# A change to a kernel

A Trainium2 kernel in raw Bass. Each change is traced through the code before it is run; then its result is given, and at the end why.

## The inputs

From the reference program:

~~~python
D_MODEL = 1024
BATCH = 1
SEQ = 128
DEPTH = 2
DEC_BATCH = 1
DEC_SEQ = 1024
PAST_LEN = 128
GRID_W = 64
MIXER_ORDER = ('rglru', 'pool')
N_MIXERS = len(MIXER_ORDER)
D_RNN = D_MODEL
N_LRU_BLOCKS = 4
LRU_BLOCK = D_RNN // N_LRU_BLOCKS
CONV_W = 4
CONV_LEFT = 2
LRU_C = 8.0
POOL_WINDOWS = (2, 4, 8, 16)
N_POOL_GROUPS = len(POOL_WINDOWS)
POOL_GROUP = D_MODEL // N_POOL_GROUPS
D_FF = -(-8 * D_MODEL // (3 * 256)) * 256
N_MOD = 6
EPS = 1e-6
POS_THETA = 10000.0
kernel_name = 'hybrid_rglru_pool_diffusion_step'
_drawn_inputs = setup_inputs
def setup_inputs(seed: int = 0) -> dict:
    key = jax.random.key(seed)
    ks = iter(jax.random.split(key, 48))
    d = D_MODEL
    def nrm(shape, scale):
        return jax.random.normal(next(ks), shape, jnp.float32) * scale
    def gain(shape):
        return 1.0 + nrm(shape, 0.05)
    def lru_lambda():
        u = jax.random.uniform(next(ks), (2, D_RNN), jnp.float32, 0.9, 0.999)
        a0 = u ** (1.0 / LRU_C)
        return jnp.log(a0) - jnp.log1p(-a0)
    inp = {}
    inp['x_prompt'] = nrm((BATCH, SEQ, d), 1.0)
    inp['x_sample'] = nrm((DEC_BATCH, DEC_SEQ, d), 1.0)
    inp['state_l0_rglru'] = nrm((DEC_BATCH, 2, D_RNN), 0.5)
    inp['c'] = nrm((DEC_BATCH, d), 1.0)
    inp['c_ctx'] = nrm((d,), 1.0)
    inp['l0_mod_w'] = nrm((d, N_MOD * d), 0.5 * d ** -0.5)
    inp['l0_mod_b'] = nrm((N_MOD * d,), 0.01)
    inp['l0_mix_pre_g'] = gain((d,))
    inp['l0_mix_post_g'] = gain((d,))
    inp['l0_w_in'] = nrm((d, 2 * D_RNN), d ** -0.5)
    inp['l0_conv_w'] = nrm((CONV_W, D_RNN), CONV_W ** -0.5)
    inp['l0_conv_b'] = nrm((D_RNN,), 0.01)
    inp['l0_gate_a_w'] = nrm((2, N_LRU_BLOCKS, LRU_BLOCK, LRU_BLOCK), LRU_BLOCK ** -0.5)
    inp['l0_gate_a_b'] = nrm((2, D_RNN), 0.01)
    inp['l0_gate_x_w'] = nrm((2, N_LRU_BLOCKS, LRU_BLOCK, LRU_BLOCK), LRU_BLOCK ** -0.5)
    inp['l0_gate_x_b'] = nrm((2, D_RNN), 0.01)
    inp['l0_lambda'] = lru_lambda()
    inp['l0_w_out'] = nrm((D_RNN, d), D_RNN ** -0.5)
    inp['l0_ffn_pre_g'] = gain((d,))
    inp['l0_ffn_post_g'] = gain((d,))
    inp['l0_ffn_w_in'] = nrm((d, 2 * D_FF), d ** -0.5)
    inp['l0_ffn_w_out'] = nrm((D_FF, d), D_FF ** -0.5)
    inp['l1_mod_w'] = nrm((d, N_MOD * d), 0.5 * d ** -0.5)
    inp['l1_mod_b'] = nrm((N_MOD * d,), 0.01)
    inp['l1_mix_pre_g'] = gain((d,))
    inp['l1_mix_post_g'] = gain((d,))
    inp['l1_pool_w'] = nrm((N_POOL_GROUPS, POOL_GROUP, POOL_GROUP), POOL_GROUP ** -0.5)
    inp['l1_pool_b'] = nrm((d,), 0.01)
    inp['l1_pool_scale'] = gain((d,))
    inp['l1_ffn_pre_g'] = gain((d,))
    inp['l1_ffn_post_g'] = gain((d,))
    inp['l1_ffn_w_in'] = nrm((d, 2 * D_FF), d ** -0.5)
    inp['l1_ffn_w_out'] = nrm((D_FF, d), D_FF ** -0.5)
    return inp
def setup_inputs(seed=0):
    import zlib
    import numpy as np
    out = dict(_drawn_inputs(seed))
    spreads = {}
    factors = {'state_l0_rglru': 8.0,
     'l0_mix_post_g': 4.17,
     'l0_gate_a_b': 36.849,
     'l0_gate_x_b': 8.0,
     'l0_ffn_pre_g': 3.031,
     'l0_ffn_post_g': 3.997,
     'l1_mod_b': 4.097,
     'l1_mix_pre_g': 4.377,
     'l1_mix_post_g': 4.257,
     'l1_pool_b': 35.158,
     'l1_pool_scale': 3.825,
     'l1_ffn_pre_g': 3.297,
     'l1_ffn_post_g': 4.248}
    for name, (base, spread) in spreads.items():
        noise = np.random.default_rng([zlib.crc32(name.encode()), seed]).standard_normal(out[name].shape)
        drawn = base * np.exp(spread * noise) if base else spread * noise
        out[name] = __import__('jax').numpy.asarray(drawn.astype(out[name].dtype))
    for name, factor in factors.items():
        out[name] = (out[name] * factor).astype(out[name].dtype)
    return out
~~~

## The kernel

This version passes the check below. Parts that the changes do not touch are left out, as marked.

~~~python
from contextlib import ExitStack
import numpy as np
import concourse.bass as bass
from concourse import mybir
F32 = mybir.dt.float32
F32R = mybir.dt.float32r
ALU = mybir.AluOpType
ACT = mybir.ActivationFunctionType
P = 128
D = 1024
KT = D // P
CTX = 128
LAT = 1024
T = CTX + LAT
NG = 3
GT = T // NG
# ... lines 17 to 19 left out
NLB = 4
GRID_W = 64
GRID_H = LAT // GRID_W
WINDOWS = (2, 4, 8, 16)
EPS = 1e-6
GC = 2048
# ... lines 26 to 28 left out
EVEN = tuple((g * GT, (g + 1) * GT) for g in range(NG))
SRC = 3 * PAD + GT
CP, LP = 2, CTX + 5
RL = T + 8
CTX_C, LAT_C = 1, 0
V_C, V_CCTX, V_CONVW, V_CONVB, V_BA, V_BX, V_LAM, V_STATE, V_POOLB = 0, 8, 16, 48, 56, 72, 88, 104, 120
V_GAIN, V_PSCALE = 128, 192
V_MODB = 200
NV = 296
# ... lines 38 to 44 stand in the diff
STAGED = 6
X_AHEAD = 6
MOD_TURNS = [2, 6, 3, 7, 0, 4, 1, 5]
FIRST_PARTS = MOD_TURNS[0::2]
STAGE_SLOT = [1, 2, 0, 3, 4, 5]
ROW_BANKS = [(7, 2 * P)] + [(i % 2, 0) for i in range(FIRST_MODS - 1)]
TURN_BANKS = (7, 2, 3, 7)
# ... lines 52 to 64 left out
STEPS = [[(0, (0, 1)), (0, (2,))] + together(range(1, NB - TURN)) + snake(list(range(NB - TURN, NB))),
# ... lines 66 to 82 left out
def stream_order():
    def mods(layer, m0, m1):
        return [("mod", layer, m) for m in range(m0, m1)]
    order = mods(0, STAGED, FIRST_MODS)
    for item in MIX_PHASES:
        order.append(item)
        order += mods(0, *MODS_BEHIND.get(item, (0, 0)))
    order += [("w_out", 0)] + mods(0, 17, 18) + [("w_out", 1), ("w_out", 2), ("w_out", 3)] + mods(0, 18, 20)
    order += [("w_out", 4), ("w_out", 5)]
    for layer in range(2):
        for s in range(len(STEPS[layer])):
# ... lines 94 to 96 left out
                order.append(("pool", POOL_AFTER[layer, s]))
            order += [("mod", of, m) for of, m in STEP_MODS.get((layer, s), [])]
    return order
# ... lines 100 to 106 stand in the diff
WEIGHT = {item: w for w, item in enumerate(i for i in STREAM if i[0] != "mod")}
MOD = {item: STAGED + m for m, item in enumerate(i for i in STREAM if i[0] == "mod")}
MOD.update({("mod", 0, m): m for m in range(STAGED)})
def landed_values():
    count, out = [0, 0], []
    for q, item in enumerate(STREAM):
        count[q % 2] += 64 if item[0] == "gates" else 16
        out.append(count[q % 2])
    return out
LANDED = landed_values()
FILLS = {(0, 0): [("rec", 2, 0, 0), ("rec", 2, 0, 1)],
         (0, 1): [("rec", 2, 0, 2), ("rec", 2, 1, 0)],
         (1, 0): [("rec", 2, 1, 1), ("rec", 2, 1, 2)],
         (1, 1): [("rec", 3, 0, g) for g in range(NG)],
         (2, 0): [("rec", 3, 1, g) for g in range(NG)],
         (2, 1): [("branch", 0, 0, 0), ("branch", 0, 0, 1)],
         (3, 0): [("branch", 0, 0, 2), ("branch", 0, 1, 0)],
         (3, 1): [("branch", 0, 1, 1), ("branch", 0, 1, 2)]}
def gate_units(n, j):
    return [("gates", n, j, d, x, g) for d, xs in ((0, (0, 1)), (1, (1, 0))) for x in xs for g in range(NG)]
def mixer_units():
    units = [("rec", n, j, g) for n in range(2) for g in range(NG) for j in range(2)]
# ... lines 129 to 135 stand in the diff
UNIT_END = {}
# ... lines 137 to 142 stand in the diff
        banks.append(p % 8 if p < UNIT["branch", 1, 0, 0] else p % 6)
        free.append(last.get(banks[p], 0))
        last[banks[p]] = p + 1
    return banks, free
P_BANK, P_FREE = unit_banks()
UNITS_ON = [max(p + 1 for p in range(P_TOTAL) if P_BANK[p] == b) for b in range(8)]
# ... lines 149 to 151 left out
def product_order():
    pairs, outs, order, n = {}, {}, [], O_FFN0
    for layer in range(2):
        for s, (b, groups) in enumerate(STEPS[layer]):
            for g in groups:
                for j in range(HB):
                    pairs[layer, s, g, j] = len(pairs)
                    order.append(("pair", pairs[layer, s, g, j]))
# ... lines 160 to 174 left out
def out_banks():
    banks = {n: n % 6 for n in range(O_FFN0)}
    banks |= {OUT["pool", g, m]: POOL_BANKS[m] for g in range(NG) for m in range(KT)}
    for layer in range(2):
        last = len(STEPS[layer]) - 1
# ... lines 180 to 188 left out
OUT_BANK = out_banks()
# ... lines 190 to 223 left out
def written_before(layer, s, g):
    before = step_before(layer, s, g)
# ... lines 226 to 248 left out
    for _, chain in heads:
# ... lines 250 to 261 left out
    for _ in pieces:
# ... lines 263 to 282 left out
def feed_forward_work():
# ... lines 284 to 294 left out
    for layer in range(2):
        for s in range(len(STEPS[layer])):
# ... lines 297 to 318 left out
            for w in next_granules(layer, s):
# ... lines 320 to 327 left out
                else:
                    before = [v for v in next_granules(layer, s)[:i] if v in ON_POOL]
# ... lines 330 to 498 left out
        for _ in SCALED_BEHIND.get(m, []):
# ... lines 500 to 513 left out
LAST_SPLITS = [WEIGHT[kind, 1, len(STEPS[1]) - 1] for kind in ("gate", "up", "down")]
LATE_UP = 16.0
def halves():
    places, late = {}, []
    for layer in range(2):
        for s, (b, groups) in enumerate(STEPS[layer]):
# ... lines 520 to 523 left out
            elif later and later[0] in LAST_SPLITS:
                for w, g in zip(later, groups):
                    places[w] = [(g, 3), (g, 5)]
            elif later and len(groups) == 1 and (layer, s) != (0, 0):
                places[later[1]] = [(groups[-1], 5), (groups[-1], 7)]
# ... lines 529 to 535 stand in the diff
    at = [(nc.sbuf_base + 31) // 32 * 32]
    def place(name, shape, dt, offset):
        return nc.alloc_sbuf_tensor_at(name, shape, dt, offset=offset)
    def region(nbytes):
        here = at[0]
        at[0] += (nbytes + 31) // 32 * 32
        return here
    r_raw = region(2 * GC * 4)
    raw = place("raw", [P, 2, GC], F32, r_raw)
    w_hi = place("w_hi", [P, 3, GC], F32R, at[0])
    mod_stage = place("mod_stage", [P, STAGED, GC], F32, region(3 * GC * 4))
    w_lo = place("w_lo", [P, 3, GC], F32R, region(3 * GC * 4))
    r_hi = region(KT * T * 4)
    r_lo = region(KT * T * 4)
# ... lines 550 to 554 left out
    r_y = region(6 * T * 4 + 2 * RL * 4)
# ... lines 556 to 560 left out
    rec = place("rec", [P, 2, RL], F32, r_y + 6 * T * 4)
# ... lines 562 to 572 left out
    mod_rows = place("mod_rows", [P, FIRST_MODS, 2 * P], F32, r_z + 4 * D)
# ... lines 574 to 582 left out
    states_t = place("states_t", [16, P], F32, r_z + 6 * T * 4)
    acc = place("acc", [P, 2, GU], F32, r_z + 7 * T * 4 - 2 * GU * 4)
    assert 4 * SRC * 4 + (NG - 1) * KT * 2 * PAD * 4 <= 7 * T * 4 - 2 * HB * T * 4 - 4 * GU * 4
    const = place("const", [P, NC], F32, region(NC * 4))
# ... lines 587 to 592 stand in the diff
    var = place("var", [P, NG, 4], F32, region(NG * 4 * 4))
    eps = place("eps", [P, 1], F32, region(4))
    states = place("states", [P, 16], F32, region(16 * 4))
    assert at[0] <= nc.sbuf_usable_end, at[0] - nc.sbuf_usable_end
    ident = const[:, C_ID:C_ID + P]
    neg_rate, half_rate = lam[:, 4, :], lam[:, 5, :]
    with ctx:
        bank = [ctx.enter_context(nc.psum_tensor(f"bank{i}", [P, 512], F32)) for i in range(8)]
        NORM_BANK, MOD_BANK, T_BANK = 6, 7, 7
        def sem(name):
            return ctx.enter_context(nc.semaphore(name))
        raw_landed = [sem("raw_landed0"), sem("raw_landed1")]
# ... lines 605 to 607 left out
        pads_ready = sem("pads_ready")
        x_landed = [sem(f"x_landed{t}") for t in range(T // P)]
        rows_turned = sem("rows_turned")
        vec_ready = sem("vec_ready")
# ... lines 612 to 617 stand in the diff
        mod_landed = [sem(f"mod_landed{m}") for m in range(STAGED)]
        mod_step, mod_summed, mod_done = sem("mod_step"), sem("mod_summed"), sem("mod_done")
        lam_exp = sem("lam_exp")
        lam_abs = sem("lam_abs")
        rate_ready = sem("rate_ready")
        p_ready = sem("p_ready")
        p_freed = sem("p_freed")
# ... lines 625 to 684 left out
        def released(w):
            item = next(i for i, n in WEIGHT.items() if n == w)
            if item[0] in ("rec", "branch", "gates"):
                return p_ready, UNIT_END[item]
            if item[0] == "w_out":
                g = max(g for g in range(NG) if item[1] in WOUT_TURNS[g])
                return out_ready, O_WOUT + KT * g + 2 * WOUT_TURNS[g].index(item[1]) + 2
            if item[0] == "pool":
                return out_ready, OUT["pool", item[1], KT - 1] + 1
            if item[0] in ("gate", "up"):
                return pair_ready, step_end(item[1], last_own(*item[1:]))[0]
            return out_ready, step_end(item[1], last_own(*item[1:]))[1]
        def slot(w):
            return w % 3
# ... lines 699 to 724 left out
        def _(sp):
            def source(item):
# ... lines 727 to 730 left out
                if kind in ("rec", "branch"):
                    c0 = (D if kind == "rec" else 0) + 2 * P * item[1]
# ... lines 733 to 743 left out
            def load(q):
                s = q % 2
                if q >= 2:
                    before = STREAM[q - 2]
# ... lines 748 to 754 stand in the diff
                        sp.wait_ge(*ready(WEIGHT[before]))
                item = STREAM[q]
                if item[0] == "gates":
                    n = item[1]
                    dst = raw[:, s, :].rearrange("p (x d k e) -> p x d k e", x=2, d=2, k=2)
                    for x, name in enumerate(("l0_gate_a_w", "l0_gate_x_w")):
                        for d in range(2):
                            sp.dma_start(dst[:, x, d], a[name][d, n].rearrange("(k p) e -> p k e", p=P)
                                         ).then_inc(raw_landed[s], 16)
                    return
                src = source(item)
                if item[0] == "pool":
                    dst = raw[:, s, :].rearrange("p (g k e) -> p g k e", g=4, k=2)
                elif item[0] == "down":
                    dst = raw[:, s, :].rearrange("p (k n) -> p k n", k=2)
                else:
                    dst = raw[:, s, :].rearrange("p (k n) -> p k n", k=KT)
                sp.dma_start(dst, src).then_inc(raw_landed[s], 16)
# ... lines 773 to 775 left out
            for t in range(T // P):
                src = a["x_prompt"][0] if t == 0 else a["x_sample"][0, (t - 1) * P:t * P, :]
                sp.dma_start(x_stage[:, t, :], src).then_inc(x_landed[t], 16)
                if t == 0:
                    sp.dma_start(pos[:, :], consts[:, NC:NC + NPOS]).then_inc(pos_landed, 16)
                if t == 2:
                    for stage_of, row, src in STAGE_ROWS(a):
                        if stage_of == 1:
                            sp.dma_start(stage[row:row + src.shape[0], 1, :], src).then_inc(stage_landed[1], 16)
                if t == X_AHEAD:
                    load_mod(MOD_TURNS[0])
            for s in range(3):
                sp.wait_ge(stage_landed[s], 16 * STAGE_DMAS[s])
# ... lines 789 to 794 left out
            while q < len(STREAM):
# ... lines 796 to 798 left out
                if item == ("w_out", 2):
                    sp.wait_ge(states_out, 1)
                    sp.dma_start(outs[2].rearrange("b s (k p) -> (b s k) p", p=P), states_t[:, :]
                                 ).then_inc(states_stored, 16)
            for n in range(12, 18):
                sp.wait_ge(last_done, n - 11)
                sp.dma_start(y_rows(n), last_stage[:, n - 12, :]).then_inc(last_stored, 16)
                if n >= 15:
                    sp.wait_ge(t_freed, n - 5)
                    sp.dma_start(y_rows(n - 6), y_stage[:, n % 3, :]).then_inc(y_stored[n % 3], 16)
            for i in range(3):
                sp.wait_ge(y_stored[i], 16 * 4)
            sp.wait_ge(last_stored, 16 * 6)
            sp.wait_ge(states_stored, 16)
        @block.tensor
        def _(pe):
            def parts(w, x):
                return (w[0], x[0]), (w[0], x[1]), (w[1], x[0])
            def product(out, weights, moving, ks, between={}, start=True, stop=True):
                last = None
                steps = [(k, part) for k in ks for part in range(3)]
                for n, (k, part) in enumerate(steps):
# ... lines 821 to 824 left out
                    last = pe.matmul(out, w, x, start=start and n == 0, stop=stop and n == len(steps) - 1)
# ... lines 826 to 830 left out
            def columns(w_slot, c, tile=None, kt=KT):
                def get(k):
                    v = [t[:, w_slot, :].rearrange("p (k n) -> p k n", k=kt) for t in (w_hi, w_lo)]
                    return [t[:, k, c * P:(c + 1) * P] for t in v]
# ... lines 835 to 837 left out
            def row_product(out, m):
                if m < STAGED:
                    pe.wait_ge(mod_landed[m], 16)
                    src = mod_stage[:, STAGE_SLOT[m], :]
                else:
                    q = Q["mod", 0, m]
                    pe.wait_ge(raw_landed[q % 2], LANDED[q])
                    src = raw[:, q % 2, :]
                for k in range(KT):
                    last = pe.matmul(out, cond[:, k, :], src[:, k * 2 * P:(k + 1) * 2 * P], start=k == 0, stop=k == KT - 1)
                return last
            def mod_row(i):
                b, c0 = ROW_BANKS[i]
                row_product(bank[b][0:2, c0:c0 + 2 * P], MOD_TURNS[i]).then_inc(rows_ready, 1)
            def turn_row(i):
                m = MOD_TURNS[i]
                pe.wait_ge(rows_copied, i + 1)
                for c in range(2):
                    col = 4 * m + 2 * c
                    last = pe.transpose(bank[TURN_BANKS[i // 2]][:, col:col + 2], mod_rows[0:2, m, c * P:(c + 1) * P], const[0:2, 0:2])
                last.then_inc(mod_done, 1)
            def mod_fold(m):
                item = next(x for x, n in MOD.items() if n == m)
                pe.wait_ge(mod_summed, 2 * (m - FIRST_SUM + 1))
                for j in range(2):
                    for c in range(2):
                        col = P * item[1] + 4 * item[2] + 2 * j + c
                        last = pe.matmul(bank[MOD_BANK][:, col:col + 1], mod_sums(m)[:, c, j * P:(j + 1) * P],
                                         ones[:, 0:1], start=True, stop=True)
                last.then_inc(mod_done, 1)
            sums, spreads, held = [0] * NG, [0] * NG, {}
            def norm_sum(g):
# ... lines 870 to 889 left out
                for c, (start, _) in enumerate(norm_tiles(t1 - t0)):
                    for half in halves:
                        last = pe.matmul(bank[b][:, c:c + 1], acc[:, half, start:start + P], ones[:, 0:1],
                                         start=half == halves[0], stop=half == halves[-1])
                last.then_inc(sum_ready[g], 1)
                sums[g] += 1
            def norm_spread(g):
# ... lines 897 to 899 left out
                for c, (start, new) in enumerate(norm_tiles(t1 - t0)):
                    last = pe.matmul(bank[norm_bank(g, n)][:, SPREAD_AT + new:SPREAD_AT + start + P],
                                     var[:, g, c:c + 1].to_broadcast([P, P]), ident[:, new - start:P],
                                     start=True, stop=True)
                last.then_inc(spread_ready[g], 1)
# ... lines 905 to 911 left out
            def turn_x(t):
                pe.wait_ge(x_landed[t], 16)
                for half in range(2):
                    b = out_bank(2 * t + half)
                    for c in range(4):
                        k = 4 * half + c
                        last = pe.transpose(b[:, c * P:(c + 1) * P], x_stage[:, t, k * P:(k + 1) * P], ident)
                    last.then_inc(out_ready, 1)
# ... lines 920 to 930 left out
            pe.wait_ge(cond_ready, 1)
# ... lines 932 to 956 left out
            def unit(u, between={}):
                kind, n, j = u[:3]
                p, g = UNIT[u], u[-1]
# ... lines 960 to 972 stand in the diff
                if kind == "gates":
                    d, x = u[3:5]
                    c = (x * 2 + d) * 2
                    product(bank[P_BANK[p]][:, 0:GT],
                            lambda k: [t[:, slot(w), (c + k) * 2 * P + j * P:(c + k) * 2 * P + (j + 1) * P]
                                       for t in (w_hi, w_lo)],
                            moving_of(u_hi, u_lo, EVEN[g]), range(2)).then_inc(p_ready, 1)
                else:
                    product(bank[P_BANK[p]][:, 0:GT], columns(slot(w), j), moving_of(mv_hi, mv_lo, EVEN[g]), range(KT),
                            between).then_inc(p_ready, 1)
            def first_units():
                w = WEIGHT["rec", 0]
# ... lines 985 to 987 left out
                for ks in (tiles[:6], tiles[6:]):
                    for u in UNITS[:2]:
                        p, j = UNIT[u], u[2]
                        last = product(bank[P_BANK[p]][:, 0:GT], columns(slot(w), j), moving_of(mv_hi, mv_lo, EVEN[0]), ks,
                                       {} if j else waits, start=ks[0] == tiles[0], stop=ks[-1] == tiles[-1])
                        if ks[-1] == tiles[-1]:
                            last.then_inc(p_ready, 1)
# ... lines 995 to 999 left out
            for u in UNITS[2:]:
# ... lines 1001 to 1006 left out
                if (kind, n, j, g) == ("branch", 3, 0, 0):
                    pe.wait_ge(states_ready, 1)
                    pe.wait_ge(p_freed, UNITS_ON[NORM_BANK])
# ... lines 1010 to 1012 left out
                def place(k, at):
                    return [lambda: upto(at)] if k else []
                return {k: between.get(k, []) + place(k, at) for k, at in zip(PLACES, places(t))}
            def out_projection(g, upto):
                for i in range(KT):
# ... lines 1018 to 1021 left out
                    if n < O_WOUT + 6:
                        pe.wait_ge(p_freed, UNITS_ON[OUT_BANK[n]])
# ... lines 1024 to 1083 left out
            def ffn_step(layer, s, upto):
                b, groups = STEPS[layer][s]
                for g in groups:
                    before = step_before(layer, s, g)
# ... lines 1088 to 1112 left out
            def turn_y(n):
# ... lines 1114 to 1118 left out
                for c in range(4):
                    last = pe.transpose(b[:, c * P:(c + 1) * P], y[:, 4 * half + c, t * P:(t + 1) * P], ident)
                last.then_inc(t_ready, 1)
# ... lines 1122 to 1126 left out
            def last_group():
                def turn(b, src, done):
                    for c in range(4):
                        last = pe.transpose(b[:, c * P:(c + 1) * P], src(c), ident)
                    last.then_inc(done, 1)
# ... lines 1132 to 1174 left out
        def _(act):
            steps = [0]
            def link(ins):
                steps[0] += 1
                ins.then_inc(act_step, 1)
                act.wait_ge(act_step, steps[0])
            act.dma_start(const[:, :], consts[:, 0:NC]).then_inc(const_landed, 16)
            for s in (0, 2):
                for stage_of, row, src in STAGE_ROWS(a):
                    if stage_of == s:
                        act.dma_start(stage[row:row + src.shape[0], s, :], src).then_inc(stage_landed[s], 16)
            for s, (c0, rows) in enumerate(((0, P), (P, 72), (V_MODB, 96))):
                act.wait_ge(rows_turned, s + 1)
                act.activation(vec[:, c0:c0 + rows], bank[NORM_BANK][:, 0:rows], ACT.Copy).then_inc(vec_ready, 1)
            act.wait_ge(vec_ready, 3)
            link(act.activation(cond[:, :, LAT_C], vec[:, V_C:V_C + KT], ACT.Silu))
            act.activation(cond[:, :, CTX_C], vec[:, V_CCTX:V_CCTX + KT], ACT.Silu).then_inc(cond_ready, 1)
            act.wait_ge(lam_abs, 1)
            act.activation(lam[:, 1, :], lam[:, 0, :], ACT.Exp, scale=-1.0).then_inc(lam_exp, 1)
            def split_hi(w):
                item = next(x for x, n in WEIGHT.items() if n == w)
                q = Q[item]
                act.wait_ge(raw_landed[q % 2], LANDED[q])
                if w >= 3:
                    s, v = released(w - 3)
                    act.wait_ge(s, v)
                else:
                    act.wait_ge(mod_done, max(done_count(w), done_count(w + 3)))
                act.activation(w_hi[:, slot(w), :], raw[:, q % 2, :], ACT.Copy).then_inc(w_hi_ready, 1)
# ... lines 1204 to 1228 left out
            def norm_hi(g, parts=range(4)):
                for part in parts:
# ... lines 1231 to 1233 left out
                    act.activation(group(mv_hi, g)[:, v], group(wide, g)[:, v], ACT.Copy).then_inc(mv_hi_done[g], 1)
# ... lines 1235 to 1257 left out
            def copy_row(i):
                b, c0 = ROW_BANKS[i]
                act.wait_ge(rows_ready, i + 1)
                act.activation(mod_rows[0:2, MOD_TURNS[i], :], bank[b][0:2, c0:c0 + 2 * P], ACT.Copy).then_inc(rows_copied, 1)
# ... lines 1262 to 1289 left out
            def norm_affine_hi(g):
                act.wait_ge(rstd_used[g], 1)
                for part in range(5):
# ... lines 1293 to 1295 left out
                    if part:
                        affines[g] += 1
                        act.wait_ge(affine_ready[g], affines[g])
                        v = slice(2 * part - 2, 2 * part)
                        act.activation(group(mv_hi, g)[:, v], group(wide, g)[:, v], ACT.Copy).then_inc(mv_hi_done[g], 1)
            norm_affine_hi(1)
            norm_hi(2)
            split_hi(1)
            def evacuate(which):
                kind, n, j, g = which
                p = UNIT[which]
                act.wait_ge(p_ready, p + 1)
                src = bank[P_BANK[p]]
                if kind == "branch":
                    act.activation(mixed[:, MIXED_AT[2 * n + j], g * GT:(g + 1) * GT], src[:, 0:GT],
                                   ACT.Gelu_apprx_tanh).then_inc(p_freed, 1)
                elif g == 0:
                    act.activation(rec[:, j, CP:CP + CTX], src[:, 0:CTX], ACT.Copy)
                    act.activation(rec[:, j, LP:LP + GT - CTX], src[:, CTX:GT], ACT.Copy).then_inc(p_freed, 1)
                else:
                    c0 = LP + g * GT - CTX
                    act.activation(rec[:, j, c0:c0 + GT], src[:, 0:GT], ACT.Copy).then_inc(p_freed, 1)
# ... lines 1318 to 1324 stand in the diff
                act.wait_ge(p_ready, p + 1)
                for c in range(2):
                    t = 2 * m + c
                    ins = act.activation(modv[:, 0, t, :], bank[P_BANK[p]][:, 2 * c:2 * c + 2], ACT.Identity,
                                         bias=vec[:, V_MODB + t:V_MODB + t + 1])
                ins.then_inc(p_freed, 1)
            def split_next(item):
                for w in NEXT_GRANULES[item]:
                    split_hi(w)
            def evacuate_together(kind, n):
                if (kind, n) == ("branch", 3):
                    act.wait_ge(scanned, 16)
                for g in range(NG):
                    if g == 2:
                        split_next((kind, n))
                    for j in range(2):
                        if (kind, n, g) == ("rec", 1, 0):
# ... lines 1342 to 1346 left out
            def mixed_hi(g, part):
# ... lines 1348 to 1354 left out
                if part == 0:
                    act.wait_ge(p_ready, UNIT["branch", 3, 1, g] + 1)
# ... lines 1357 to 1359 left out
            def u_split_hi(n, j):
                act.wait_ge(conv_done, 2 * n + j + 1)
                act.activation(u_hi[:, j, :], u[:, j, :], ACT.Copy).then_inc(u_hi_done, 1)
            def gates(n, j):
                pair = 2 * n + j
                p = UNIT["gates", n, j, 0, 0, 0]
                for i, (_, _, _, d, x, g) in enumerate(gate_units(n, j)):
                    col = 8 * d + pair
                    dst, bias = ((lru_a, V_BA), (lru_i, V_BX))[x]
                    if pair and g == 0:
                        act.wait_ge(*((scanned, 2 * pair - 1 + d) if x == 0 else (i_used, 2 * pair - 1 + d)))
                    act.wait_ge(p_ready, p + i + 1)
                    act.activation(dst[:, d, g * GT:(g + 1) * GT], bank[P_BANK[p + i]][:, 0:GT], ACT.Sigmoid,
                                   bias=vec[:, bias + col:bias + col + 1]).then_inc(p_freed, 1)
                if j == 1 and n < NLB - 1:
                    u_split_hi(n + 1, 0)
                if pair == 0:
                    act.wait_ge(rate_ready, 1)
                act.wait_ge(p_freed, p + 12)
                if pair:
                    act.wait_ge(h_ready, pair)
# ... lines 1381 to 1393 stand in the diff
            evacuate_together("rec", 0)
            for j in range(2):
                u_split_hi(0, j)
            evacuate_together("rec", 1)
            for n in range(NLB):
                for j in range(2):
                    gates(n, j)
                    for fill in FILLS[n, j]:
# ... lines 1402 to 1409 stand in the diff
            act.activation(states_t[:, :], bank[NORM_BANK][0:16, 0:P], ACT.Copy).then_inc(states_out, 1)
            def take_wout(g, i):
                n, m = O_WOUT + KT * g + i, wout_tile(g, i)
# ... lines 1413 to 1415 left out
                src = bank[OUT_BANK[n]][:, 0:GT]
                act.activation(norm_squares_of(g, 1)[:, m], src, ACT.Square).then_inc(squares[g], 1)
                squared[g] += 1
                act.activation(group(y, g)[:, m], src, ACT.Copy).then_inc(wout_taken, 1)
            def out_projection(upto):
                def split(item):
                    upto(DUE["ACT", "split", WEIGHT[item]])
                    split_hi(WEIGHT[item])
# ... lines 1424 to 1427 left out
                def takes(g, first, last):
# ... lines 1429 to 1448 left out
            def ffn_evacuate(layer, s, g, js=range(HB), upto=lambda t: None):
                t0, t1 = cols(layer, s, g)
                for j in js:
# ... lines 1452 to 1462 left out
                    before = written_before(layer, s, g)
                    if before:
                        act.wait_ge(out_ready, OUT[(*before, KT - 1)] + 1)
                    act.activation(hid_hi[:, j, t0:t1], h, ACT.Copy).then_inc(hid_hi_done, 1)
            def copy_fresh(layer, s, due, n, g, m):
# ... lines 1468 to 1472 left out
                act.activation(y[:, m, t0:t1], bank[OUT_BANK[n]][:, 0:t1 - t0], ACT.Copy).then_inc(fresh_taken, 1)
# ... lines 1474 to 1588 left out
            def take_turned(n):
# ... lines 1590 to 1593 left out
                act.activation(y_stage[:, i, :], bank[BESIDE_BANK if n == TURN_BESIDE else LATE_TURNS.get(n, T_BANK)][:, :],
                               ACT.Copy).then_inc(t_freed, 1)
# ... lines 1596 to 1648 left out
        def _(dve):
            steps = [0]
            def link(ins):
                steps[0] += 1
                ins.then_inc(dve_step, 1)
                dve.wait_ge(dve_step, steps[0])
# ... lines 1655 to 1664 left out
            def mod_sum(m, ks=range(KT)):
                item = next(x for x, n in MOD.items() if n == m)
                n, q = m - FIRST_SUM, Q[item]
                src = raw[:, q % 2, :]
                if 0 in ks:
                    dve.wait_ge(raw_landed[q % 2], LANDED[q])
# ... lines 1671 to 1815 left out
            def split_lo(w):
                q = Q[next(x for x, n in WEIGHT.items() if n == w)]
                dve.wait_ge(w_hi_ready, w + 1)
                dve.tensor_tensor(w_lo[:, slot(w), :], raw[:, q % 2, :], w_hi[:, slot(w), :].bitcast(F32),
                                  ALU.subtract).then_inc(w_lo_dve, 1)
# ... lines 1821 to 1828 left out
            def take_x(t):
                for half in range(2):
                    n = 2 * t + half
                    dve.wait_ge(out_ready, n + 1)
                    src = bank[OUT_BANK[n]][:, :].rearrange("p (k t) -> p k t", k=4)
# ... lines 1834 to 1861 left out
            dve.wait_ge(cond_ready, 1)
# ... lines 1863 to 1865 left out
            def norm_lo(g, part, done):
                dve.wait_ge(mv_hi_done[g], done)
                v = slice(2 * part, 2 * part + 2)
                dve.tensor_tensor(group(mv_lo, g)[:, v], group(wide, g)[:, v],
                                  group(mv_hi, g)[:, v].bitcast(F32), ALU.subtract).then_inc(mv_ready[g], 1)
# ... lines 1871 to 1904 left out
            dve.memset(rec[:, :, :], 0.0).then_inc(pads_ready, 1)
            def conv(n, j):
                k = 2 * n + j
                dve.wait_ge(p_freed, UNIT["rec", n, j, NG - 1] + 1)
# ... lines 1909 to 1921 left out
            def lru_input(s):
                n, j, d = s // 4, s // 2 % 2, s % 2
                dve.wait_ge(p_freed, UNIT["gates", n, j, d, 1, NG - 1] + 1)
                link(dve.tensor_tensor(lru_i[:, d, :], lru_i[:, d, :], u[:, j, :], ALU.mult))
            def lru_step(s):
# ... lines 1927 to 1948 left out
                else:
                    link(ins)
# ... lines 1951 to 1953 left out
            def u_split_lo(n, j):
                dve.wait_ge(u_hi_done, 2 * n + j + 1)
                dve.tensor_tensor(u_lo[:, j, :], u[:, j, :], u_hi[:, j, :].bitcast(F32), ALU.subtract
# ... lines 1957 to 1961 left out
            for n in range(NLB):
                for j in range(2):
                    s = 4 * n + 2 * j
                    lru_input(s)
# ... lines 1966 to 1973 stand in the diff
                    lru_step(s)
                    lru_step(s + 1)
            dve.wait_ge(h_stored, 16 * KT)
            for n in range(3):
                dve.wait_ge(h_loaded[n], 16)
                dve.wait_ge(p_freed, UNIT_END["branch", n])
# ... lines 1980 to 1985 left out
            def mixed_lo(g, part):
# ... lines 1987 to 1989 left out
                dve.tensor_tensor(group(mv_lo, g)[:, t0:t1], group(mixed, g)[:, s0:s0 + t1 - t0],
                                  group(mv_hi, g)[:, t0:t1].bitcast(F32), ALU.subtract).then_inc(mv_ready[g], (t1 - t0) // 2)
            dve.wait_ge(h_loaded[3], 16)
            for g in range(NG):
                dve.wait_ge(p_freed, UNIT["branch", 3, 1, g] + 1)
# ... lines 1995 to 2003 left out
            dve.wait_ge(p_freed, UNIT["turn", FIRST_SUM - 1, 0, 0] + 1)
# ... lines 2005 to 2044 left out
            def ffn_add(layer, s, g, upto=lambda t: None):
                before = written_before(layer, s, g)
                t0, t1 = cols(layer, s, g)
                for m in range(KT):
                    n = OUT[layer, s, g, m]
                    dst, src = y[:, m, t0:t1], bank[OUT_BANK[n]][:, 0:t1 - t0]
                    if before is None:
# ... lines 2052 to 2055 left out
                        dve.tensor_copy(dst, src).then_inc(out_taken, 1)
                    elif n not in FRESH:
                        upto(DUE.get(("DVE", "add", n)))
                        dve.wait_ge(out_ready, n + 1)
                        dve.wait_ge(*taken(OUT[(*before, m)]))
                        dve.tensor_tensor(dst, dst, src, ALU.add).then_inc(out_taken, 1)
# ... lines 2062 to 2108 left out
            def windows(g, k, i):
# ... lines 2110 to 2115 left out
                src, span, t = pool_src[:, b], 1, 0
                while span < w:
# ... lines 2118 to 2121 left out
                    src, span, t = pool_sum[:, t], span * 2, 1 - t
# ... lines 2123 to 2185 left out
            def last_group():
# ... lines 2187 to 2192 left out
                dve.wait_ge(w_lo_dve, len(ON_DVE))
# ... lines 2194 to 2214 left out
        def _(pool):
            steps = [0]
            def link(ins):
                steps[0] += 1
                ins.then_inc(pool_step, 1)
                pool.wait_ge(pool_step, steps[0])
            def split_lo(w):
                item = next(x for x, n in WEIGHT.items() if n == w)
                q = Q[item]
                pool.wait_ge(w_hi_ready, w + 1)
                pool.tensor_tensor(w_lo[:, slot(w), :], raw[:, q % 2, :], w_hi[:, slot(w), :].bitcast(F32),
                                   ALU.subtract).then_inc(w_lo_pool, 1)
            sums = [0] * NG
            acc_held = {}
            def acc_tile(g, m):
# ... lines 2230 to 2242 left out
                else:
                    link(ins)
            def norm_acc(g):
                for m in range(1, KT):
                    acc_tile(g, m)
# ... lines 2248 to 2253 stand in the diff
            link(pool.tensor_tensor(s2, s, s, ALU.mult))
            link(pool.tensor_scalar(t, s2, 1.0 / 17, 1.0 / 15, ALU.mult, ALU.add))
            for odd in (13, 11, 9, 7, 5, 3, 1):
                link(pool.tensor_tensor(t, t, s2, ALU.mult))
                link(pool.tensor_scalar(t, t, 1.0 / odd, None, ALU.add))
            link(pool.tensor_tensor(t, t, s, ALU.mult))
            link(pool.tensor_scalar(lam[:, 2, :], lam[:, 2, :], 0.0, 0.5, ALU.max, ALU.mult))
            link(pool.tensor_tensor(s, t, lam[:, 2, :], ALU.add))
            link(pool.tensor_scalar(neg_rate, s, -16.0, None, ALU.mult))
            pool.tensor_scalar(half_rate, s, 8.0, None, ALU.mult).then_inc(rate_ready, 1)
            def store_h(k):
                pool.wait_ge(h_ready, k + 1)
                pool.dma_start(scratch_h[:, k, :], lru_f[:, :]).then_inc(h_stored, 16)
# ... lines 2267 to 2275 stand in the diff
            pool.wait_ge(scanned, 16)
            for n in range(3):
                pool.dma_start(h_sum[:, 2 * n:2 * n + 2, :], scratch_h[:, 2 * n:2 * n + 2, :]).then_inc(h_loaded[n], 16)
            split_next(("branch", 1))
            split_next(("branch", 2))
            pool.wait_ge(mixed_ready, 2)
            pool.dma_start(h_sum[:, 0:2, :], scratch_h[:, 6:8, :]).then_inc(h_loaded[3], 16)
            split_next(("branch", 3))
            def ffn_step(layer, s, upto):
                for w in ([WEIGHT["down", layer, s]] if own(layer, s) == s else []) + next_granules(layer, s):
                    if w in ON_POOL:
# ... lines 2287 to 2289 left out
                        split_lo(w)
# ... lines 2291 to 2306 left out
                    acc_tile(g, m)
            upto = merged(TIMES, [(("POOL", name, g), chain(g)) for name, chain in
                                  (("first", first_norms), ("junction", junction), ("last", last_norm)) for g in range(NG)])
            for layer in range(2):
# ... lines 2311 to 2319 stand in the diff
HI_BEFORE_FFN = 4 + len(MIXED_PARTS)
SPLIT_LAG = 4
ALTERNATE_NORMS = (1, 2, 3, 4, 5, 6)
SPREAD_AT = 8
# ... lines 2324 to 2330 left out
def after_pairs(lag):
    places = {}
    for (layer, s), mods in STEP_MODS.items():
        first = PAIR[layer, s, STEPS[layer][s][1][0], 0]
        i0 = 1 if (layer, s) == (0, 1) and not lag else 0
        places |= {first + i + lag: MOD["mod", *m] for i, m in enumerate(mods[i0:])}
# ... lines 2337 to 2341 left out
def STAGE_ROWS(a):
# ... lines 2343 to 2360 left out
    return [(s, row, flat(a[name])) for s, row, name in rows]
STAGE_DMAS = (9, 9, 2)
def constants():
    quarter = D // 4
    omega = (1.0 / (10000.0 ** (np.arange(quarter, dtype=np.float32) / np.float32(quarter)))).astype(np.float32)
    def emb(n):
        ang = np.arange(n, dtype=np.float32)[:, None] * omega[None, :]
        e = np.concatenate([np.sin(ang), np.cos(ang)], axis=-1).astype(np.float32)
        return e.T.reshape(4, P, n).transpose(1, 0, 2).reshape(P, 4 * n)
    edge = []
# ... lines 2371 to 2377 stand in the diff
        'l0_gate_x_b', 'l0_lambda', 'l0_w_out', 'l0_ffn_pre_g', 'l0_ffn_post_g', 'l0_ffn_w_in', 'l0_ffn_w_out',
        'l1_mod_w', 'l1_mod_b', 'l1_mix_pre_g', 'l1_mix_post_g', 'l1_pool_w', 'l1_pool_b', 'l1_pool_scale',
        'l1_ffn_pre_g', 'l1_ffn_post_g', 'l1_ffn_w_in', 'l1_ffn_w_out']
_OUTS = [(1, CTX, D), (1, LAT, D), (1, 2, D)]
def kernel(**inputs):
# ... lines 2383 to 2386 left out
    for name in _INS:
        arrays[f"in_{name}"] = np.ascontiguousarray(inputs[name])
# ... lines 2389 to 2397 left out
~~~

## The check

Each version is built for the chip and then run in the instruction-level simulator with its race detector on. The run must end, and the outputs must be finite and agree with the reference within bounds. A version can fail by a data race, a semaphore race, a deadlock, NaN or inf, wrong values, a read of memory that it has not written, or a refusal by the build. The simulator fills memory that was never written with NaN and refuses most reads of bytes that still belong to an earlier tile.

## Change 1, to the kernel above

~~~diff
--- before.py
+++ after.py
@@ -38,7 +38,8 @@
 G_MIXPRE, G_MIXPOST, G_FFNPRE, G_FFNPOST = 0, 8, 16, 24
 C_ID, C_EDGE = 0, P
 EDGES = [(w, w // 2, w // 2 - 1) for w in WINDOWS]
-NC = C_EDGE + sum(a + b for _, a, b in EDGES)
+C_FOLD = C_EDGE + sum(a + b for _, a, b in EDGES)
+NC = C_FOLD + 2
 NPOS = 4 * GRID_H + 4 * GRID_W
 FIRST_MODS = 8
 FIRST_SUM = 16
@@ -100,7 +101,7 @@
 MIX_PHASES = [("rec", 0), ("rec", 1), ("gates", 0), ("rec", 2), ("gates", 1), ("rec", 3), ("gates", 2),
               ("branch", 0), ("gates", 3), ("branch", 1), ("branch", 2), ("branch", 3)]
 MODS_BEHIND = {("rec", 2): (8, 9), ("gates", 1): (9, 10), ("rec", 3): (10, 11), ("gates", 2): (11, 12),
-               ("branch", 0): (12, 13), ("gates", 3): (13, 14), ("branch", 1): (14, 15), ("branch", 2): (15, 16),
+               ("branch", 0): (12, 13), ("gates", 3): (13, 15), ("branch", 1): (15, 16),
                ("branch", 3): (16, 17)}
 STREAM = stream_order()
 Q = {item: q for q, item in enumerate(STREAM)}
@@ -129,7 +130,7 @@
     for n in range(NLB):
         for j in range(2):
             m = FIRST_MODS + 2 * n + j
-            units += gate_units(n, j) + [("row", m, 0, 0)] + FILLS[n, j] + [("turn", m, 0, 0)]
+            units += gate_units(n, j) + [("row", m, 0, 0)] + FILLS[n, j][:1] + [("turn", m, 0, 0)] + FILLS[n, j][1:]
     return units + [("branch", n, j, g) for n in range(1, NLB) for g in range(NG) for j in range(2)]
 UNITS = mixer_units()
 UNIT = {u: p for p, u in enumerate(UNITS)}
@@ -137,6 +138,8 @@
 for _u, _p in UNIT.items():
     UNIT_END[_u[:2]] = _p + 1
 P_TOTAL = len(UNITS)
+BEHIND_ROW = {1: 4, 2: 5, 3: 6, 4: 7, 5: 8, 7: 9}
+ROW_SLOT_OF = [BEHIND_ROW.get(i, BEHIND_ROW.get(i + 1)) for i in range(2 * NLB)]
 def unit_banks():
     banks, free, last = [], [], {}
     for p in range(P_TOTAL):
@@ -529,7 +532,7 @@
     return places, late
 HALVES, AFTER_POOL = halves()
 DVE_SPLITS = [*[WEIGHT["w_out", i] for i in range(2, 6)], WEIGHT["gate", 0, 0], WEIGHT["up", 0, 0]]
-ON_DVE = sorted([0, 4, 5, 6, 7, 8, 9, *DVE_SPLITS, *HALVES, *AFTER_POOL, LAST_SPLITS[-1]])
+ON_DVE = sorted([0, *DVE_SPLITS, *HALVES, *AFTER_POOL, LAST_SPLITS[-1]])
 ON_POOL = [w for w in range(len(WEIGHT)) if w not in ON_DVE]
 def program(nc, a, scratch_x, scratch_h, consts, outs):
     ctx = ExitStack()
@@ -587,6 +590,7 @@
     ones = place("ones", [P, P], F32, region(P * 4))
     vec = place("vec", [P, NV], F32, region(NV * 4))
     cond = place("cond", [P, KT, 2], F32, region(KT * 2 * 4))
+    cond_parts = place("cond_parts", [P, KT, 4], F32R, region(KT * 4 * 4))
     modv = place("modv", [P, 2, 48, 2], F32, region(2 * 96 * 4))
     coef = place("coef", [P, 2, 4, KT, 2], F32, region(2 * 4 * KT * 2 * 4))
     lam = place("lam", [P, 6, 16], F32, region(6 * 16 * 4))
@@ -612,6 +616,7 @@
         cond_ready = sem("cond_ready")
         ones_ready = sem("ones_ready")
         w_hi_ready = sem("w_hi_ready")
+        row_parts = sem("row_parts")
         w_lo_dve, w_lo_pool = sem("w_lo_dve"), sem("w_lo_pool")
         lam_inverse = sem("lam_inverse")
         rows_ready, rows_copied = sem("rows_ready"), sem("rows_copied")
@@ -748,7 +753,7 @@
                     if before[0] == "mod" and MOD[before] < FIRST_MODS:
                         sp.wait_ge(mod_done, done_count(MOD[before]))
                     elif before[0] == "mod" and MOD[before] < FIRST_SUM:
-                        sp.wait_ge(p_freed, UNIT["turn", MOD[before], 0, 0] + 1)
+                        sp.wait_ge(p_ready, UNIT["turn", MOD[before], 0, 0] + 1)
                     elif before[0] == "mod":
                         sp.wait_ge(mod_summed, 2 * (MOD[before] - FIRST_SUM + 1))
                     else:
@@ -960,13 +965,20 @@
                 if P_FREE[p]:
                     pe.wait_ge(p_freed, P_FREE[p])
                 if kind == "row":
-                    row_product(bank[P_BANK[p]][0:2, 0:2 * P], n).then_inc(p_ready, 1)
+                    pe.wait_ge(row_parts, n - FIRST_MODS + 1)
+                    s = slot(ROW_SLOT_OF[n - FIRST_MODS])
+                    for i in range(2 * KT):
+                        v = slice(i // 2 * 2 * P, (i // 2 + 1) * 2 * P)
+                        last = pe.matmul(bank[P_BANK[p]][0:4, 0:2 * P], cond_parts[:, i // 2, :], (w_hi, w_lo)[i % 2][:, s, v],
+                                         start=i == 0, stop=i == 2 * KT - 1)
+                    last.then_inc(p_ready, 1)
                     return
                 if kind == "turn":
                     pe.wait_ge(p_freed, UNIT["row", n, 0, 0] + 1)
-                    row = raw[0:2, Q["mod", 0, n] % 2, :]
+                    row = raw[0:4, Q["mod", 0, n] % 2, :]
                     for c in range(2):
-                        last = pe.transpose(bank[P_BANK[p]][:, 2 * c:2 * c + 2], row[:, c * P:(c + 1) * P], const[0:2, 0:2])
+                        last = pe.matmul(bank[P_BANK[p]][:, 2 * c:2 * c + 2], row[:, c * P:(c + 1) * P],
+                                         const[0:4, C_FOLD:C_FOLD + 2], start=True, stop=True)
                     last.then_inc(p_ready, 1)
                     return
                 w = WEIGHT[kind, n]
@@ -1318,7 +1330,7 @@
             def evacuate_row(m):
                 p = UNIT["row", m, 0, 0]
                 act.wait_ge(p_ready, p + 1)
-                act.activation(raw[0:2, Q["mod", 0, m] % 2, 0:2 * P], bank[P_BANK[p]][0:2, 0:2 * P], ACT.Copy
+                act.activation(raw[0:4, Q["mod", 0, m] % 2, 0:2 * P], bank[P_BANK[p]][0:4, 0:2 * P], ACT.Copy
                                ).then_inc(p_freed, 1)
             def take_turn(m):
                 p = UNIT["turn", m, 0, 0]
@@ -1381,13 +1393,16 @@
                 for d in range(2):
                     col = 8 * d + pair
                     link(act.activation(lru_m[:, d, :], lru_a[:, d, :], ACT.Tanh, scale=half_rate[:, col:col + 1]))
+                evacuate_row(FIRST_MODS + pair)
+                if pair in BEHIND_ROW:
+                    act.wait_ge(p_ready, UNIT["row", FIRST_MODS + pair, 0, 0] + 1)
+                    split_hi(BEHIND_ROW[pair])
                 for d in range(2):
                     col = 8 * d + pair
                     act.activation(lru_a[:, d, :], lru_a[:, d, :], ACT.Exp, scale=neg_rate[:, col:col + 1]
                                    ).then_inc(gates_ready, 1)
                 if j == 1 and n < NLB - 1:
                     u_split_hi(n + 1, 1)
-                evacuate_row(FIRST_MODS + pair)
                 for d in range(2):
                     act.activation(lru_m[:, d, :], lru_m[:, d, :], ACT.Sqrt).then_inc(gates_ready, 1)
             act.wait_ge(pads_ready, 1)
@@ -1402,8 +1417,9 @@
                         kind, m, tile, g = fill
                         act.wait_ge(conv_done, 2 * (m - 1) + tile + 1 if kind == "rec" else 7 + tile)
                         evacuate(fill)
-                    take_turn(FIRST_MODS + 2 * n + j)
-                    split_next(("gates", n, j))
+                        if fill == FILLS[n, j][0]:
+                            take_turn(FIRST_MODS + 2 * n + j)
+            split_next(("gates", NLB - 1, 1))
             for n in range(1, 4):
                 evacuate_together("branch", n)
             act.wait_ge(states_turned, 1)
@@ -1966,8 +1982,6 @@
                     lru_input(s + 1)
                     if n < NLB - 1:
                         conv(n + 1, j)
-                    for w in NEXT_GRANULES["gates", (2 * n + j - 1) // 2, 1 - j] if s else []:
-                        split_lo(w)
                     if j == 1 and n < NLB - 1:
                         u_split_lo(n + 1, 0)
                         u_split_lo(n + 1, 1)
@@ -2248,6 +2262,7 @@
             for g in range(NG):
                 norm_acc(g)
             split_lo(1)
+            pool.wait_ge(cond_ready, 1)
             pool.wait_ge(lam_inverse, 1)
             z, s, s2, t = lam[:, 1, :], lam[:, 3, :], lam[:, 4, :], lam[:, 5, :]
             link(pool.tensor_tensor(s, s, z, ALU.mult))
@@ -2267,9 +2282,25 @@
             def split_next(item):
                 for w in NEXT_GRANULES[item]:
                     split_lo(w)
+            def row_split(i):
+                q, w = Q["mod", 0, FIRST_MODS + i], ROW_SLOT_OF[i]
+                src = raw[:, q % 2, :]
+                pool.wait_ge(raw_landed[q % 2], LANDED[q])
+                pool.wait_ge(*released(w - 3))
+                if i and ROW_SLOT_OF[i - 1] == w:
+                    pool.wait_ge(p_ready, UNIT["row", FIRST_MODS + i - 1, 0, 0] + 1)
+                link(pool.tensor_copy(w_hi[:, slot(w), :], src))
+                pool.tensor_tensor(w_lo[:, slot(w), :], src, w_hi[:, slot(w), :].bitcast(F32), ALU.subtract
+                                   ).then_inc(row_parts, 1)
             split_next(("rec", 1))
-            for k in range(KT - 1):
-                store_h(k)
+            link(pool.tensor_copy(cond_parts[:, :, 0:2], cond[:, :, :]))
+            link(pool.tensor_tensor(cond_parts[:, :, 2:4], cond[:, :, :], cond_parts[:, :, 0:2].bitcast(F32), ALU.subtract))
+            for i in range(2 * NLB):
+                row_split(i)
+                if i:
+                    store_h(i - 1)
+                if i in BEHIND_ROW:
+                    split_lo(BEHIND_ROW[i])
             split_next(("gates", NLB - 1, 1))
             store_h(KT - 1)
             pool.wait_ge(h_stored, 16 * KT)
@@ -2311,9 +2342,7 @@
                 for s in range(len(STEPS[layer])):
                     ffn_step(layer, s, upto)
             upto(ENDLESS)
-NEXT_GRANULES = {("rec", 0): [], ("rec", 1): [2, 3], ("gates", 0, 0): [4], ("gates", 0, 1): [5], ("gates", 1, 0): [6],
-                 ("gates", 1, 1): [7], ("gates", 2, 0): [8], ("gates", 2, 1): [9], ("gates", 3, 0): [],
-                 ("gates", 3, 1): [10], ("branch", 1): [11], ("branch", 2): [12], ("branch", 3): [13]}
+NEXT_GRANULES = {("rec", 0): [], ("rec", 1): [2, 3], ("gates", 3, 1): [10], ("branch", 1): [11], ("branch", 2): [12], ("branch", 3): [13]}
 WEIGHTS = set(WEIGHT.values())
 MIXED_AT = [6, 7, 0, 1, 2, 3, 4, 5]
 MIXED_PARTS = ((0, 2), (2, 6), (6, 8))
@@ -2371,7 +2400,8 @@
     for w, left, right in EDGES:
         edge += [w / (w // 2 + t) for t in range(left)]
         edge += [w / (w - t) for t in range(1, right + 1)]
-    out = np.concatenate([np.eye(P), np.tile(np.array(edge)[None], (P, 1)), emb(GRID_H), emb(GRID_W)], axis=1)
+    fold = (np.arange(P)[:, None] % 2 == np.arange(2)[None]).astype(np.float32)
+    out = np.concatenate([np.eye(P), np.tile(np.array(edge)[None], (P, 1)), fold, emb(GRID_H), emb(GRID_W)], axis=1)
     return np.ascontiguousarray(out.astype(np.float32))
 _INS = ['x_prompt', 'x_sample', 'state_l0_rglru', 'c', 'c_ctx', 'l0_mod_w', 'l0_mod_b', 'l0_mix_pre_g',
         'l0_mix_post_g', 'l0_w_in', 'l0_conv_w', 'l0_conv_b', 'l0_gate_a_w', 'l0_gate_a_b', 'l0_gate_x_w',
~~~

### Trace

1. Hunks in order.
- C_FOLD, NC + 2: two more const columns.
- MODS_BEHIND: mods 13 and 14 follow gates 3, mod 15 follows branch 1, none follows branch 2.
- Units: "turn" comes after the first fill.
- BEHIND_ROW and ROW_SLOT_OF are new.
- ON_DVE loses 4..9, which enter ON_POOL.
- cond_parts is a new [P,8,4] F32R tensor.
- row_parts is a new semaphore.
- SP waits on p_ready of the turn, not p_freed.
- PE row: 16 F32R matmuls from w_hi/w_lo into bank[0:4,0:256]. PE turn: a K=4 matmul against fold.
- ACT: four rows evacuated, row and split_hi moved before Exp, take_turn after fill 0.
- DVE: split_lo removed from the scan loop.
- Pool: cond_ready wait, row_split, interleaved store_h and split_lo.
- NEXT_GRANULES loses the gate keys except (3,1). constants() gains fold.

2. Indices. Weights: rec0=0, rec1=1, gates0=2, rec2=3, gates1=4, rec3=5, gates2=6, branch0=7, gates3=8, branch1=9, branch2=10. ROW_SLOT_OF = 4,4,5,6,7,8,9,9, so slots 1,1,2,0,1,2,0,0. Stream: mod8 q6, gates1 q7, mod9 q8, rec3 q9, mod10 q10, gates2 q11, mod11 q12, branch0 q13, mod12 q14, gates3 q15, mod13 q16, mod14 q17, branch1 q18, mod15 q19, branch2 q20, branch3 q21, mod16 q22. From q21 the numbering is as before.

3. Can row_split overwrite weights still in use? `pool.wait_ge(*released(w - 3))`: i=0 waits for the end of rec 1 (slot 1). i=2 waits for gates 0. i=3 waits for rec 2, whose last fill is in (1,0), before row 3. i=5 waits for rec 3, last used in FILLS[2,0], before row 5. i=6 waits for gates 2, finished in (2,1). Rows 1 and 7 reuse the previous row's slot and also wait on p_ready of that row. Each released unit precedes its row in PE order, so the waits are reachable and sufficient.

4. Can ACT overwrite the row parts early? split_hi(4) in pair 1 runs after `act.wait_ge(p_ready, UNIT["row", ...] + 1)`, and row 1 is the last reader of slot 1. The same holds for pairs 2, 3, 4, 5, 7. Pair 6 has no split, and row 7 waits for row 6. Pool's split_lo then waits on w_hi_ready, which follows that. The w_hi_ready order is 4,5,6,7,8,9,10, and Pool's split_lo order is 1,2,3,4..9,10, ascending as its counter needs. The body of ready() is left out; its other uses do not contradict a count by list.

5. Are granules ready for their users? gates1 (w4) is split behind row 1, before gates(1,0). rec3 (w5) is split behind row 2, used in (1,1). gates2 (w6) is split behind row 3, used at (2,0). branch0 (w7) behind row 4, used in FILLS[2,1]. gates3 (w8) behind row 5, used at (3,0). branch1 (w9) behind row 7, used after the loop. None is late.

6. Does SP deadlock? Row 1 needs q8: turn of mod8 plus q7 (ready(3)). Row 2 needs q10: turn 9, and q9 needs ready(4), made behind row 1. Row 3 needs q12: turn 10, and q11 needs ready(5), behind row 2. Row 5 needs q16: turn 12, and q15 needs ready(7), behind row 4. Row 6 needs q17: ready(8), behind row 5. Row 7 needs q19: turn 14, and q18 needs turn 13. q20 needs ready(9), behind row 7; q19 is issued first. Each dependency points backwards.

7. ACT now waits for the row before Exp, hence before that pair's scan. Does Pool need that scan? Before row_split(i), Pool does store_h(i-2), which waits for h_ready i-1, the scan of pair i-2. store_h(i-1) comes after row_split(i), so there is no ring with pair i. DVE at pair i may wait for store_h(i-1), behind row_split(i). That split needs turn i-1, whose row is evacuated by ACT in pair i-1 after h_ready i-1. Its first fill waits only for a conv from an earlier iteration: (1,1) needs conv_done 5, made by conv(2,0) in iteration (1,0). It closes at every pair.

8. Raw buffer. Pool reads raw, PE's row follows row_parts, ACT writes raw[0:4] after p_ready, PE's turn waits on p_freed of the row, SP reloads after p_ready of the turn. The turn is the last raw reader, and increments attached to the matmul mark completion. ACT's later PSUM read does not touch raw, so p_ready suffices. The raw_landed value cannot run ahead, because q+2 loads only after the turn.

9. p_freed order. Units go 12 gates, row, fill 0, turn, other fills; ACT evacuates in that order, `if fill == FILLS[n, j][0]` inside the loop. Each list has at least two fills. P_FREE and UNITS_ON are recomputed. DVE's later wait on turn 15 covers modv.

10. Pool's same-engine chains. The w_hi copy is linked before the subtract, and both cond_parts writes are linked before any row_parts increment. cond is read after cond_ready; its first Silu is linked. The Trainium skill warns that Q7 cores are not a barrier to one another; here the waits are present, and operands are SBUF only.

11. Arithmetic. Columns 0:2 of cond_parts are the high parts (latent, context) and 2:4 the low parts. The 16 matmuls sum k=0..7 over w_hi and w_lo, so rows r and r+2 hold the two halves. fold[p,c] = (p%2==c) gives row0+row2 and row1+row3, the same column layout as the transpose. Moving width is 256, within a bank. The first matmul alone has start=True. The turn's two start=True writes go to disjoint columns without accumulation, so clearing bits is harmless. Both operands are F32R in the row, both F32 in the turn.

12. Const layout: concatenate puts fold after the edges, at C_FOLD=154, NC=156; pos still reads from NC. const's rounded region stays 640 bytes. cond_parts adds 128. The printed regions with 7*T*4 assumed for r_z sum to 16384+24576+24576+36864+36864+36928+32256 = 208448, plus small ones 640+512+1184+64+128+768+512+384+64+32+64 = 4352, giving 212800 of about 212992 before sbuf_base. That is tight, but the size of r_z and lines 550-582 are left out, so the total cannot be formed.

13. Is a removed key still used? split_next is called with (gates,3,1), rec and branch only; the DVE lookup is gone. No printed call breaks.

14. Weighing. No fault found. The riskiest access is Pool's write into live weight slots, closed by `released(w - 3)` and the row p_ready waits. What remains is the tight SBUF total and unseen helpers. The forecast is a pass.

Verdict before the run: it passes the check (chance of passing: 83 in 100).

### Result

The version passed the check. It also gave the right result on a Trainium2 chip.

## Why change 1 passed

A near version deadlocked:

~~~text
DeadlockException: Deadlock detected!
simulate(): machine quiescent with 43 timeline(s) still parked — deadlock:
  core 0 I-15372: parked on SemWait { wait: SyncWait { sync_type: semaphore, id: 140, ant_name: Some("p_ready"), wait_mode: sem_ge_imm, wait_value: Some(139), wait_reg: None }, receive_overhead_ns: 8 }
  core 0 I-176: parked on SemWait { wait: SyncWait { sync_type: semaphore, id: 124, ant_name: Some("w_lo_pool"), wait_mode: sem_ge_imm, wait_value: Some(9), wait_reg: None }, receive_overhead_ns: 0 }
[cut]
~~~

From that version to this one:

~~~diff
--- before.py
+++ after.py
@@ -102,5 +102,5 @@
               ("branch", 0), ("gates", 3), ("branch", 1), ("branch", 2), ("branch", 3)]
 MODS_BEHIND = {("rec", 2): (8, 9), ("gates", 1): (9, 10), ("rec", 3): (10, 11), ("gates", 2): (11, 12),
-               ("branch", 0): (12, 13), ("gates", 3): (13, 14), ("branch", 1): (14, 15), ("branch", 2): (15, 16),
+               ("branch", 0): (12, 13), ("gates", 3): (13, 15), ("branch", 1): (15, 16),
                ("branch", 3): (16, 17)}
 STREAM = stream_order()
~~~

The easiest place to break is SP's in-order stream against splits made only behind a row. `BEHIND_ROW = {1: 4, 2: 5, 3: 6, 4: 7, 5: 8, 7: 9}` puts the split of weight 9 (branch 1) behind row 7, which multiplies mod 15. SP reloads a raw half only after the item two places earlier is done with: `ready` for a weight, the turn's `p_ready` for mods 8 to 15.

The near version streamed branch 1 at q17, mod 14 at q18, branch 2 at q19 and mod 15 at q20. Load q19 waits for weight 9's split, that split waits for row 7, and row 7 needs q20, which SP issues after q19. The message fits. Weights 1 to 9 are all on Pool, so `w_lo_pool` 9 is weight 9's low part, likely awaited by SP for q19. Row 7 is unit 138 (12 + 114 + 12), so `p_ready` 139 is its completion, which ACT awaits in `evacuate_row` before weight 9's split; no printed Pool wait asks for that value.

`("gates", 3): (13, 15), ("branch", 1): (15, 16)` gives mod 13 at q16, mod 14 at q17, branch 1 at q18, mod 15 at q19 and branch 2 at q20. Load q19 waits only for mod 14's turn, and the wait for weight 9 moves to q20, behind the load row 7 needs. The rule, from the code: no load ahead of a row's data may wait for a split made behind that row.

The trace in hindsight. The forecast was right. Step 6 decided it: "q20 needs ready(9), behind row 7; q19 is issued first", exactly the order whose reverse deadlocked. It skipped row 4, which also closes: q13 waits for weight 6, split behind row 3.

Step 7 is false in "Its first fill waits only for a conv from an earlier iteration". In pair 0 the first fill needs `conv_done` 3, made by conv(1, 0) in that same iteration. It follows two `lru_input` calls, whose printed waits need only pair 0's gate evacuations, so those add no ring. Its "That split needs turn i-1" is also false at i=6: mod 14 is q17, whose load waits for weight 8 (q15), split behind row 5, not for mod 13's turn. That order closes too, as step 6 says.

Step 7's DVE wait on `store_h`, step 4's use of `ready` and step 12's assumed r_z size rested on left-out lines. The pass settles that this version has no such hang and fits SBUF.

To carry over. When weight splits are moved behind a consumer fed by the same in-order double-buffered load stream, list for each such consumer every load issued up to its own, and check that none waits for a split made only after that consumer.
